# A change to a kernel

A Trainium2 kernel in Tile. Each change is traced through the code before it is run; then its result is given, and at the end why.

## The inputs

From the reference program:

~~~python
D_MODEL = 2048
BATCH = 1
SEQ = 256
DEPTH = 2
S5_WIDTH = D_MODEL // 2
S5_GROUP = 16
S5_GROUPS = S5_WIDTH // S5_GROUP
S5_STATE = 64
RET_WIDTH = D_MODEL // 2
RET_HEADS = 4
RET_HEAD_DIM = RET_WIDTH // RET_HEADS
RET_CHUNK = 128
RET_ROPE_THETA = 10000.0
EVEN_IN_WIDTH = S5_WIDTH + 4 * RET_WIDTH
ATT_HEADS = 16
ATT_KV_HEADS = 4
ATT_HEAD_DIM = D_MODEL // ATT_HEADS
ATT_GROUP = ATT_HEADS // ATT_KV_HEADS
ATT_WINDOW = 128
ATT_BLOCK = 128
ROPE_THETA = 500000.0
ROPE_DIM = ATT_HEAD_DIM // 4
ODD_IN_WIDTH = (ATT_HEADS + 2 * ATT_KV_HEADS) * ATT_HEAD_DIM
D_FF = 4 * D_MODEL
N_EVEN = (DEPTH + 1) // 2
N_ODD = DEPTH // 2
DEEPNORM_ALPHA = (2 * DEPTH) ** 0.25
DEEPNORM_BETA = (8 * DEPTH) ** -0.25
LN_EPS = 1e-5
HEAD_NORM_EPS = 1e-6
NEG_INF = -1e30
kernel_name = 'hybrid_s5_retention_swa_encoder'
F32 = jnp.float32
~~~

The reference program's inputs, by name, type and shape:

~~~text
x: float32 [1, 256, 2048]
ln_g: float32 [2, 2, 2048]
ln_b: float32 [2, 2, 2048]
mlp_w1: float32 [2, 2048, 8192]
mlp_w2: float32 [2, 8192, 2048]
even_w_in: float32 [1, 2048, 5120]
even_w_out: float32 [1, 2048, 2048]
s5_lambda_re: float32 [1, 2, 64, 64]
s5_lambda_im: float32 [1, 2, 64, 64]
s5_log_step: float32 [1, 2, 64]
s5_b_re: float32 [1, 2, 64, 64, 16]
s5_b_im: float32 [1, 2, 64, 64, 16]
s5_c_re: float32 [1, 2, 64, 16, 64]
s5_c_im: float32 [1, 2, 64, 16, 64]
s5_d: float32 [1, 64, 16]
s5_w_glu: float32 [1, 1024, 1024]
s5_b_glu: float32 [1, 1024]
ret_log_decay: float32 [1, 2, 4]
odd_w_in: float32 [1, 2048, 3072]
odd_w_out: float32 [1, 2048, 2048]
attn_sink: float32 [1, 16]
~~~

## The kernel

This version passes the check below. Parts that the changes do not touch are left out, as marked.

~~~python
import math
from contextlib import ExitStack
import numpy as np
import concourse.bass as bass
import concourse.bacc as bacc
import concourse.tile as tile
from concourse import mybir
from concourse.bass_utils import run_bass_kernel_spmd
F32 = mybir.dt.float32
F32R = mybir.dt.float32r
I32 = mybir.dt.int32
AF = mybir.ActivationFunctionType
ALU = mybir.AluOpType
AX = mybir.AxisListType
PSUM = bass.MemoryType.PSUM
DRAM = bass.MemoryType.DRAM
D = 2048
L = 256
FF = 8192
ALPHA = float(4.0 ** 0.25)
NG = FF // 1024
C_ID = 0
C_RC = 128
C_RS = C_RC + 256
C_DF = C_RS + 256
C_OC = C_DF + 512
C_OS = C_OC + 32
C_BAND = C_OS + 32
C_D16 = C_BAND + 512
C_END = C_D16 + 16
MAGIC = 12582912.0
LOG2E = 1.4426950408889634
LN2_HI = 0.693359375
LN2_LO = -2.12194440e-4
PI2_1 = 6.28125
PI2_2 = 0.0019350051879882812
PI2_3 = 2.0 * math.pi - PI2_1 - PI2_2
INV_2PI = 0.15915494309189535
def unit(d, q):
    return q // 4 * 32 + d * 16 + q % 4 * 4
class Trunk:
    def __init__(self, tc, I, out):
        self.tc = tc
        self.nc = tc.nc
        self.I = I
        self.out = out
    def ps(self):
        return self.pp.tile([128, 512], F32, name="ps", tag="ps")
    def tt(self, o, a, b, op):
        self.nc.vector.tensor_tensor(o, a, b, op=op)
    def mul(self, o, a, b):
        self.tt(o, a, b, ALU.mult)
    def add(self, o, a, b):
        self.tt(o, a, b, ALU.add)
    def sub(self, o, a, b):
        self.tt(o, a, b, ALU.subtract)
    def ts(self, o, a, s1, op0, s2=None, op1=None):
        if s2 is None:
            self.nc.vector.tensor_scalar(o, a, s1, None, op0=op0)
        else:
            self.nc.vector.tensor_scalar(o, a, s1, s2, op0=op0, op1=op1)
    def stt(self, o, a, s, b, op0, op1):
        self.nc.vector.scalar_tensor_tensor(o, a, s, b, op0=op0, op1=op1)
    def split(self, hi, lo, src):
        self.nc.scalar.copy(hi, src)
        self.sub(lo, src, hi.bitcast(F32))
    def rsqrt(self, out, v, eps, w):
        ve = self.sm.tile([128, w], F32, name="rs_ve", tag="rs_ve")
        self.ts(ve, v, eps, ALU.add)
        self.nc.gpsimd.tensor_tensor(out, ve, self.mhalf[:, 0:w], op=ALU.pow)
    def load(self, dst, src):
        with self.tc.issue_after(self.last):
            self.nc.sync.dma_start(dst, src)
    def weight_order(self):
        r4, r2 = range(4), range(2)
        o = [("even_w_in", n, kc) for n in (0, 1, 2, 4, 6, 8, 3, 5, 7, 9) for kc in r4]
        o += [("even_w_out", n, kc) for a in (0, 2) for kc in (2, 3) for n in (a, a + 1)]
        o += [("w_glu", n, kc) for n in r2 for kc in r2]
        o += [("even_w_out", n, kc) for n in r4 for kc in r2]
        for l in r2:
            if l == 1:
                o += [("odd_w_in", n, kc) for n in (4, 5, 0, 1, 2, 3) for kc in r4]
                o += [("odd_w_out", *x) for x in self.ODD_OUT] + [("odd_w_out", 3, kc) for kc in r4]
            for g in range(NG + 1):
                if g < NG:
                    o += [("mlp_w1", l, n, kc) for n in (2 * g, 2 * g + 1) for kc in r4]
                if g > 0:
                    o += [("mlp_w2", l, 2 * g - 2 + kc, n) for n in r4 for kc in r2]
        return o
    OA, B0, B1, B2 = 3, 16, 22, 32
    LG, KL, LB, AH, LP = 4, 3, 3, 3, 5
    S4, AS, AT, AO = 6, 0, 6, 8
    IN0, SCAN, OUT0 = 7, 9, 17
    TD, VD, KN, LM, LO, SY, LY, BB = 3, 6, 7, 9, 16, 18, 21, 14
    ODD_OUT = [(0, 0), (0, 1), (0, 2), (1, 0), (1, 1), (1, 2), (0, 3), (1, 3), (2, 0), (2, 1), (2, 2), (2, 3)]
    def weights(self, name, *idx):
        while len(self.wready) <= self.ahead and self.wnext < len(self.worder):
            nm, *ix = self.worder[self.wnext]
            self.wnext += 1
            src = self.I[nm]
            for i in ix:
                src = src[i]
            self.wready.append(((nm, *ix), self.wload(src)))
        key, (ws, self.after) = self.wready.pop(0)
        assert key == (name, *idx), (key, name, idx)
        return ws
    def wload(self, src):
        nc = self.nc
        raw = self.wp.tile([128, 4, 512], F32, name="wraw", tag="wraw")
        self.last = nc.sync.dma_start(raw, src).ins
        res = []
        for b in range(2):
            pool = self.wpools[self.wcount % len(self.wpools)]
            self.wcount += 1
            hi = pool.tile([128, 2, 512], F32R, name="whi", tag="whi")
            lo = pool.tile([128, 2, 512], F32R, name="wlo", tag="wlo")
            src = raw[:, 2 * b:2 * b + 2, :]
            c = nc.scalar.copy(hi, src).ins
            d = nc.vector.tensor_tensor(lo, src, hi.bitcast(F32), op=ALU.subtract).ins
            res += [(hi[:, 0, :], lo[:, 0, :]), (hi[:, 1, :], lo[:, 1, :])]
        return res, (c, d)
    def mm3(self, o, a, b, first, last):
        nc = self.nc
        (ah, al), (bh, bl) = a, b
        nc.tensor.matmul(o, lhsT=ah, rhs=bh, start=first, stop=False)
        nc.tensor.matmul(o, lhsT=ah, rhs=bl, start=False, stop=False)
        nc.tensor.matmul(o, lhsT=al, rhs=bh, start=False, stop=last)
    def at(self, tick, phase, fn):
        self.plan.setdefault((tick, phase), []).append(fn)
    def run_phase(self, phase):
        with ExitStack() as st:
            for k in range(2):
                if self.OA >> k & 1 and self.after:
                    st.enter_context(self.tc.issue_after(self.after[k]))
            for fn in self.plan.pop((self.t, phase), ()):
                fn()
    def pre(self):
        self.t += 1
        self.run_phase(0)
    def mid(self):
        self.run_phase(1)
    def post(self):
        self.run_phase(2)
    def gemm_n(self, lhs, seq, nk, wsrc, evac):
        pss, done = {}, {}
        for n, kc in seq:
            ws = self.weights(*wsrc(n, kc))
            self.pre()
            if n not in pss:
                pss[n], done[n] = [self.ps(), self.ps()], 0
            for kk in range(4):
                if kk == 2:
                    self.mid()
                for m in range(2):
                    self.mm3(pss[n][m], lhs(kc * 4 + kk, m), ws[kk],
                             done[n] == 0 and kk == 0, done[n] == nk - 1 and kk == 3)
            done[n] += 1
            self.post()
            if done[n] == nk:
                for m in range(2):
                    evac(n, m, pss[n][m])
    def gemm_ms(self, lhs, ns, nk, wsrc, evac):
        ws = {}
        for m in range(2):
            for n in ns:
                ps = self.ps()
                for kc in range(nk):
                    if m == 0:
                        ws[n, kc] = self.weights(*wsrc(n, kc))
                    self.pre()
                    for kk in range(4):
                        if kk == 2:
                            self.mid()
                        self.mm3(ps, lhs(kc * 4 + kk, m), ws[n, kc][kk],
                                 kc == 0 and kk == 0, kc == nk - 1 and kk == 3)
                    self.post()
                evac(n, m, ps)
    def gemm_t(self, rhs, n, nk, wsrc, evac):
        nc = self.nc
        pss = [self.ps().rearrange("p (a b) -> p a b", a=2) for _ in range(2)]
        for kc in range(nk):
            ws = self.weights(*wsrc(n, kc))
            self.pre()
            for kk in range(4):
# ... lines 185 to 189 left out
                for f in range(4):
                    c = slice(f * 128, f * 128 + 128)
                    o = pss[f // 2][:, f % 2, :]
                    nc.tensor.matmul(o, lhsT=wh[:, c], rhs=xh, start=(k == 0 and f % 2 == 0), stop=False)
                    nc.tensor.matmul(o, lhsT=wh[:, c], rhs=xl, start=False, stop=False)
                    nc.tensor.matmul(o, lhsT=wl[:, c], rhs=xh, start=False,
                                     stop=(k == 4 * nk - 1 and f % 2 == 1))
            self.post()
        for t in range(2):
            evac(n, t, pss[t])
    def new_xT(self):
        self.xh = [self.gp.tile([128, 8, 256], F32R, name="xh", tag="s8") for _ in range(2)]
        self.xl = [self.gp.tile([128, 8, 256], F32R, name="xl", tag="s8") for _ in range(2)]
    def xT_chunk(self, src, m, c):
        ps = self.ps()
        for j in range(4):
            self.nc.tensor.transpose(ps[:, j * 128:(j + 1) * 128], src[:, j * 128:(j + 1) * 128], self.ident)
        ps = ps.rearrange("p (a b) -> p a b", a=4)
        k0 = (c % 2) * 4
        t = slice(m * 128, m * 128 + 128)
        self.split(self.xh[c // 2][:, k0:k0 + 4, t], self.xl[c // 2][:, k0:k0 + 4, t], ps)
    def x_lhs(self, k, m):
        t = slice(m * 128, m * 128 + 128)
        return self.xh[k // 8][:, k % 8, t], self.xl[k // 8][:, k % 8, t]
    def x_rhs(self, k):
        return self.xh[k // 8][:, k % 8, :], self.xl[k // 8][:, k % 8, :]
    def ln_params(self, pool, tags, l, i, final=False):
        def rows():
            self.lng = pool.tile([128, D], F32, name="lng", tag=tags[0])
            self.load(self.lng, self.I["ln_g"][l, i].partition_broadcast(128))
            self.lnb = pool.tile([128, D], F32, name="lnb", tag=tags[1])
            self.load(self.lnb, self.I["ln_b"][l, i].partition_broadcast(128))
        self.ln_rows = rows
        if final:
            rows()
            return
        self.lnT = self.sm.tile([128, 2, 16], F32, name="lnT", tag="lnT")
        self.load(self.lnT, self.I["ln_T"][l, i])
    def ln_stats(self, m, c):
        if c == 0:
            self.st[m] = self.sm.tile([128, 4, 6], F32, name="st", tag="st")
        self.nc.vector.bn_stats(self.st[m][:, c, :], self.acc[:, m, c * 512:(c + 1) * 512])
    def ln_chunk(self, m, c, mv, rstd):
        nc = self.nc
        ps = self.ps()
        for j in range(4):
            k = c * 4 + j
            nc.tensor.transpose(ps[:, j * 128:(j + 1) * 128], self.acc[:, m, k * 128:(k + 1) * 128], self.ident)
        v = self.scr[0].tile([128, 4, 128], F32, name="lnv", tag=self.scr[1])
        for j in range(4):
# ... lines 240 to 245 left out
    def ln_gain(self, m, c):
        cs = slice(c * 512, (c + 1) * 512)
        a = self.acc[:, m, cs]
        self.mul(a, a, self.lng[:, cs])
        self.add(a, a, self.lnb[:, cs])
    def ln_apply(self, m, final=False, later=0):
        nc = self.nc
        mv = self.sm.tile([128, 2], F32, name="mv", tag="mv")
        nc.vector.bn_aggr(mv, self.st[m].rearrange("p a b -> p (a b)"))
        rstd = self.sm.tile([128, 1], F32, name="rstd", tag="rstd")
# ... lines 256 to 270 left out
    def evac_acc(self, m, n, ps, alpha):
        a = self.acc[:, m, n * 512:(n + 1) * 512]
        if alpha:
            self.stt(a, a, ALPHA, ps, ALU.mult, ALU.add)
        else:
            self.add(a, ps, a)
    def mlp(self, l, hp, final):
        nc = self.nc
        def up(g):
            hh = hp.tile([128, 8, 256], F32R, name="hh", tag="hh")
            hl = hp.tile([128, 8, 256], F32R, name="hl", tag="hl")
            def sq(ps):
                r = hp.tile([128, 512], F32, name="r", tag="r")
                s = hp.tile([128, 512], F32, name="s", tag="s")
                nc.scalar.activation(r, ps, AF.Relu)
                nc.gpsimd.tensor_tensor(s, r, r, op=ALU.mult)
                return s
            def evac_t(n, t, ps):
                s = sq(ps.rearrange("p a b -> p (a b)")).rearrange("p (a b) -> p a b", a=2)
                f = (n % 2) * 4 + t * 2
                self.split(hh[:, f:f + 2, :], hl[:, f:f + 2, :], s)
            def evac_n(n, m, ps):
                s = sq(ps)
                def tr():
                    pt = self.ps()
                    for i in range(4):
                        nc.tensor.transpose(pt[:, i * 128:(i + 1) * 128], s[:, i * 128:(i + 1) * 128], self.ident)
                    t = slice(m * 128, m * 128 + 128)
                    self.split(hh[:, 0:4, t], hl[:, 0:4, t], pt.rearrange("p (a b) -> p a b", a=4))
                self.at(self.t + 2, 0, tr)
# ... lines 301 to 310 left out
            def lhs(k, m):
                t = slice(m * 128, m * 128 + 128)
                return hh[:, k, t], hl[:, k, t]
            def evac(n, m, ps):
                self.evac_acc(m, n, ps, g == 0)
                if last:
                    self.ln_stats(m, n)
                    if n == 3:
                        self.ln_apply(m, final, self.LG)
# ... lines 320 to 325 left out
        for g in range(NG):
            H = up(g)
# ... lines 328 to 334 left out
    def s5_tmp(self, nm):
        i = ("ex_x", "ex_n", "ex_r", "ex_q", "ex_s", "step", "y", "em1", "mag", "th").index(nm)
        if self.tmps[i // 4] is None:
            self.tmps[i // 4] = self.ep.tile([128, 4, 64], F32, name="tmps", tag="s1")
        return self.tmps[i // 4][:, i % 4, :]
    def s5_expm1(self, x, out_e=None, out_m1=None):
        t = self.s5_tmp
        xc, n, r, q, s = t("ex_x"), t("ex_n"), t("ex_r"), t("ex_q"), t("ex_s")
        self.ts(xc, x, -88.1, ALU.max, 88.7, ALU.min)
        self.ts(n, xc, LOG2E, ALU.mult, MAGIC, ALU.add)
        self.ts(n, n, MAGIC, ALU.subtract)
# ... lines 346 to 357 left out
    def cmul(self, o, x, y, t):
        (o_r, o_i), (x_r, x_i), (y_r, y_i) = o, x, y
        self.mul(t[0], x_r, y_r)
        self.mul(t[1], x_i, y_i)
        self.sub(o_r, t[0], t[1])
        self.mul(t[0], x_r, y_i)
        self.mul(t[1], x_i, y_r)
        self.add(o_i, t[0], t[1])
    def s5_params(self):
        nc = self.nc
        ep = self.ep
        t = self.s5_tmp
        lam = ep.tile([128, 3, 64], F32, name="lam", tag="s1")
# ... lines 371 to 402 left out
        self.pw = ep.tile([128, 3, 9, 64], F32, name="pw", tag="pw")
# ... lines 404 to 406 left out
        self.add(pw[:, 0, 1, :], mag, cm1)
        nc.vector.tensor_copy(pw[:, 1, 1, :], sn)
        yield
        nr, ni = em1, sn
        self.add(nr, em1, cm1)
        den, t1, t2 = t("ex_r"), t("ex_x"), t("ex_n")
        self.mul(t1, lr, lr)
        self.mul(t2, li, li)
        self.add(den, t1, t2)
        nc.vector.reciprocal(den, den)
        self.z = ep.tile([128, 2, 64], F32, name="z", tag="s1")
        self.mul(t1, nr, lr)
        self.mul(t2, ni, li)
        self.add(t1, t1, t2)
        self.mul(self.z[:, 0, :], t1, den)
        self.mul(t1, ni, lr)
        self.mul(t2, nr, li)
        self.sub(t1, t1, t2)
        self.mul(self.z[:, 1, :], t1, den)
        yield
        for base, lo, cnt in ((1, 2, 1), (2, 3, 2), (4, 5, 4)):
            tt = [ep.tile([128, cnt, 64], F32, name=f"pwt{i}", tag="s1") for i in range(2)]
            o = tuple(pw[:, r, lo:lo + cnt, :] for r in range(2))
            x = tuple(pw[:, r, 1:1 + cnt, :] for r in range(2))
            b = tuple(pw[:, r, base, :].unsqueeze(1).to_broadcast([128, cnt, 64]) for r in range(2))
            self.cmul(o, x, b, tt)
        self.a8 = ep.tile([128, 2, 2, 64], F32, name="a8", tag="a8")
        nc.scalar.copy(self.a8[:, 0, 0, :], pw[:, 0, 8, :])
        nc.scalar.copy(self.a8[:, 1, 1, :], pw[:, 0, 8, :])
        nc.scalar.copy(self.a8[:, 0, 1, :], pw[:, 1, 8, :])
        nc.scalar.mul(self.a8[:, 1, 0, :], pw[:, 1, 8, :], -1.0)
        self.add(pw[:, 2], pw[:, 0], pw[:, 1])
        self.sub(pw[:, 1], pw[:, 1], pw[:, 0])
        yield
    def s5_bbar(self):
        b = self.b_in
        self.bb = bb = self.gp.tile([128, 2, 64, 16], F32, name="bb", tag="s8")
        for h in range(4):
            cs = slice(16 * h, 16 * h + 16)
            tt = [self.ep.tile([128, 16, 16], F32, name=f"bbt{i}", tag="s2") for i in range(2)]
            z = tuple(self.z[:, r, cs].unsqueeze(2).to_broadcast([128, 16, 16]) for r in range(2))
            self.cmul((bb[:, 0, cs], bb[:, 1, cs]), (b[:, 0, cs], b[:, 1, cs]), z, tt)
            yield
    def s5_pow(self, r, c0, k0, rev):
        a = self.pw[:, r, k0:k0 + 8, c0:c0 + 4]
        if rev:
            a = a[:, ::-1, :]
        return a.rearrange("p k q -> p q k").unsqueeze(3).to_broadcast([128, 4, 8, 16])
    def s5_prod(self, o, x, c0, k0, rev, conj):
        ep = self.ep
        sm = self.sm.tile([128, 4, 16], F32, name="xs", tag="xs", bufs=1)
        self.add(sm, x[:, 0], x[:, 1])
        t = [ep.tile([128, 4, 8, 16], F32, name=f"xt{i}", tag="s2") for i in range(2)]
        xb = [a.unsqueeze(2).to_broadcast([128, 4, 8, 16]) for a in (x[:, 0], x[:, 1], sm)]
        re, dif, tot = (self.s5_pow(r, c0, k0, rev) for r in range(3))
        f = lambda a: a.rearrange("p a b c -> p (a b c)")
        o0, o1 = (o[:, r].rearrange("p a b -> p (a b)") for r in range(2))
        k1 = o[:, 1].rearrange("p q (s c) -> p q s c", s=8)
        self.mul(k1, re, xb[2])
        self.mul(t[0], tot, xb[1])
        self.sub(o0, o1, f(t[0]))
        self.mul(t[1], dif, xb[0])
        if conj:
            self.stt(o1, o1, -1.0, f(t[1]), ALU.mult, ALU.subtract)
        else:
            self.add(o1, o1, f(t[1]))
    def s5_in(self, d, q, tick, vtick):
        nc, ep = self.nc, self.ep
        c0 = unit(d, q)
        st = {}
        def make():
            st["F"] = Fm = ep.tile([128, 2, 4, 128], F32, name="Fm", tag="s4")
            self.s5_prod(Fm, self.bb[:, :, c0:c0 + 4], c0, 1, d == 0, False)
        def trans():
            st["T"] = FT = ep.tile([128, 8, 128], F32, name="FT", tag="s4")
            for r in range(2):
                ps = self.ps()
                for i in range(4):
                    nc.tensor.transpose(ps[:, i * 128:(i + 1) * 128], st["F"][:, r, i, :], self.ident)
                nc.scalar.copy(FT[:, r * 4:r * 4 + 4, :], ps.rearrange("p (a b) -> p a b", a=4))
        def state():
            V = self.ps()
            for r in range(2):
                for i in range(4):
                    g = (q * 4 + i) * 2
                    j = r * 4 + i
                    nc.tensor.matmul(V[:, j * 64:(j + 1) * 64], lhsT=st["T"][:, j, :],
                                     rhs=self.U[:, g:g + 2, :].rearrange("p a b -> p (a b)"), start=True, stop=True)
            V = V.rearrange("p (r i g j) -> p r i g j", r=2, i=4, g=2)
            for h in range(2):
                src = V[h * 64:(h + 1) * 64, :, :, h, :]
                if d == 1:
                    src = src[:, :, :, ::-1]
                nc.scalar.copy(self.G[h * 64:(h + 1) * 64, :, c0:c0 + 4, :], src)
        self.at(tick, 0, make)
        self.at(tick + self.TD // 3, self.TD % 3, trans)
        self.at(tick + self.VD // 3, self.VD % 3, state)
    def s5_scan(self, half, j0, j1):
        ep = self.ep
        ps = slice(32 * half, 32 * half + 32)
        a8 = self.a8[:, :, :, ps]
        G = self.G[:, :, ps, :]
        for j in range(j0, j1):
            t = ep.tile([128, 2, 2, 32], F32, name="sc1", tag="sc1")
            p = G[:, :, :, j - 1].unsqueeze(2).to_broadcast([128, 2, 2, 32])
            self.mul(t, p, a8)
            for x in range(2):
                self.add(G[:, :, :, j], G[:, :, :, j], t[:, x])
    def s5_out(self, q, tick):
        nc, ep = self.nc, self.ep
        st = {"E": [None, None], "c": [None, None]}
        def load_c(d):
            st["c"][d] = c = ep.tile([128, 2, 4, 16], F32, name="c", tag="s1")
            self.load(c, self.I["s5_c"][:, :, unit(d, q):unit(d, q) + 4])
        def make(d):
            c0 = unit(d, q)
            st["E"][d] = Em = ep.tile([128, 2, 4, 128], F32, name="Em", tag="s4")
            self.s5_prod(Em, st["c"][d], c0, 0, d == 1, True)
        def stage(d):
            c0 = unit(d, q)
            S = self.stg[d]
            for h in range(2):
                hs = slice(h * 64, (h + 1) * 64)
                kb = (0 if d == 0 else 64) + 16 * h
                nc.scalar.copy(S[hs, :, :, kb:kb + 16], self.bb[hs, :, c0:c0 + 4])
                yb = (32 if d == 0 else 0) + 32 * h
                if d == 0:
                    nc.scalar.copy(S[hs, :, :, yb + 1:yb + 32], self.G[hs, :, c0:c0 + 4, 0:31])
                else:
                    nc.scalar.copy(S[hs, :, :, yb:yb + 31], self.G[hs, :, c0:c0 + 4, 30::-1])
        def mm(d):
            if d == 0:
                st["YK"] = self.ps()
            YK, S = st["YK"], self.stg[d]
            for i in range(4):
                for r in range(2):
                    w = 128 if d == 0 and r == 0 else 96
                    nc.tensor.matmul(YK[:, i * 128 + 32 * d:i * 128 + 32 * d + w],
                                     lhsT=st["E"][d][:, r, i, :], rhs=S[:, r, i, 0:w],
                                     start=(d == 0 and i == 0 and r == 0),
                                     stop=(d == 1 and i == 3 and r == 1))
            if d == 1:
                YK = YK.rearrange("p (i x) -> p i x", i=4)
                st["KT"] = KT = ep.tile([128, 2, 4, 32], F32, name="KT", tag="s1")
                for e in range(2):
                    nc.scalar.copy(KT[:, e], YK[:, :, 96 * e:96 * e + 32])
                st["y1"] = y1 = ep.tile([128, 4, 64], F32, name="y1", tag="s1")
                nc.scalar.copy(y1, YK[:, :, 32:96])
        def kern():
            kt = self.ps()
            for d in range(2):
                nc.tensor.transpose(kt[:, d * 128:(d + 1) * 128],
                                    st["KT"][:, d].rearrange("p a b -> p (a b)"), self.ident)
            kc = ep.tile([128, 240], F32, name="kc", tag="s1")
            nc.scalar.copy(kc[:, 0:128], kt[:, 128:256])
            nc.scalar.copy(kc[:, 128:240], kt[:, 16:128])
            mid = kc[:, 112:128]
            self.add(mid, kt[:, 0:16], mid)
            self.stt(mid, self.d16, self.s5d[:, q:q + 1], mid, ALU.mult, ALU.add)
            st["kd"] = kd = self.dp.tile([128, 240], F32, name="kd", tag="kd", bufs=3)
            nc.gpsimd.dma_start(kd, kc)
        def load_m():
            st["M"] = Mt = ep.tile([128, 8, 128], F32, name="Mt", tag="s4")
            kv = st["kd"].rearrange("(g c) x -> c g x", g=8)
            for s in range(8):
                nc.gpsimd.dma_start(Mt[16 * s:16 * s + 16], kv[:, :, (7 - s) * 16:(7 - s) * 16 + 128])
        def local():
            yl = self.ps()
            for g in range(8):
                nc.tensor.matmul(yl[:, g * 32:(g + 1) * 32], lhsT=st["M"][:, g, :], rhs=self.U[:, q * 8 + g, :],
                                 start=True, stop=True)
            yv = ep.tile([128, 256], F32, name="yv", tag="s1")
            self.add(yv, yl[:, 0:256], st["y1"].rearrange("p a b -> p (a b)"))
            nc.scalar.activation(yv, yv, AF.Gelu_apprx_tanh)
            st["yv"] = yv
        def store_y():
            yv = st["yv"]
            st["yd"] = yd = self.dp.tile([128, 256], F32, name="yd", tag="yd", bufs=3)
            ydv = yd.rearrange("(g c) (t j) -> t c g j", g=8, t=8)
            for t in range(8):
                nc.sync.dma_start(ydv[t], yv[16 * t:16 * t + 16].rearrange("p (g j) -> p g j", g=8))
        def load_y():
            if q == 0:
                self.yg = self.gp.tile([128, 8, 256], F32, name="yg", tag="s8")
            nc.gpsimd.dma_start(self.yg[:, q, :], st["yd"])
        for d in range(2):
            self.at(tick + d - 1, 0, lambda d=d: load_c(d))
            self.at(tick + d, 0, lambda d=d: (make(d), stage(d)))
            self.at(tick + d, 2, lambda d=d: mm(d))
        for d, fn in ((self.KN, kern), (self.LM, load_m), (self.LO, local), (self.SY, store_y), (self.LY, load_y)):
            self.at(tick + d // 3, d % 3, fn)
    def s5_load_u(self, half):
        nc = self.nc
        if half == 0:
            self.U = self.gp.tile([128, 64, 32], F32, name="U", tag="s8")
        uv = self.u_dr[half].rearrange("(g c) (s j) -> s c g j", c=16, s=8)
        for s in range(8):
            nc.sync.dma_start(self.U[16 * s:16 * s + 16, 32 * half:32 * half + 32, :], uv[s])
    def s5_plan(self, t0):
        nc, ep = self.nc, self.ep
        def start():
            self.G = self.gp.tile([128, 2, 64, 32], F32, name="G", tag="s16")
            self.stg = []
            for d in range(2):
                S = ep.tile([128, 2, 4, 128 - 32 * d], F32, name=f"stg{d}", tag=f"stg{d}")
                nc.gpsimd.memset(S, 0.0)
                self.stg.append(S)
        self.at(t0, 0, start)
        i = 0
        for half in range(2):
            for d in range(2):
                for q in range(4 * half, 4 * half + 4):
                    self.s5_in(d, q, t0 + i, t0 + i + 1)
                    i += 1
        for half in range(2):
            a = t0 + 8 * half + self.SCAN
            for k in range(8):
                self.at(a + k, 0, lambda half=half, k=k: self.s5_scan(half, max(1, 4 * k), 4 * k + 4))
        e0 = t0 + self.OUT0
        for q in range(8):
            self.s5_out(q, e0 + 2 * q)
    def glu_in(self, c):
        if c == 0:
            self.yh = self.gp.tile([128, 8, 256], F32R, name="yh", tag="s8")
            self.yl = self.gp.tile([128, 8, 256], F32R, name="yl", tag="s8")
        cs = slice(2 * c, 2 * c + 2)
        self.split(self.yh[:, cs, :], self.yl[:, cs, :], self.yg[:, cs, :])
    def glu(self):
        nc, ep, gp = self.nc, self.ep, self.gp
        self.sh = gp.tile([128, 8, 256], F32R, name="sh", tag="s8")
        self.sl = gp.tile([128, 8, 256], F32R, name="sl", tag="s8")
        def evac(n, t, ps):
            f = n * 4 + t * 2
            sg = ep.tile([128, 2, 256], F32, name="sg", tag="s2")
            p = ep.tile([128, 2, 256], F32, name="sp", tag="s2")
            for i in range(2):
                nc.scalar.activation(sg[:, i, :], ps[:, i, :], AF.Sigmoid, bias=self.bglu[:, f + i:f + i + 1])
                self.mul(p[:, i, :].rearrange("p (j t) -> p t j", t=8),
                         sg[:, i, :].rearrange("p (t j) -> p t j", t=8),
                         self.yg[:, f + i, :].rearrange("p (t j) -> p t j", t=8))
            self.split(self.sh[:, f:f + 2, :], self.sl[:, f:f + 2, :], p)
        for n in range(2):
            self.gemm_t(lambda k: (self.yh[:, k, :], self.yl[:, k, :]), n, 2,
                        lambda n, kc: ("w_glu", n, kc), evac)
    def ret_rot(self, ps, m, dst, scale):
        nc, ep = self.nc, self.ep
        v = lambda a: a.rearrange("p (h x d) -> p h x d", h=2, x=2)
        cos = self.rc[:, 0, m, :].unsqueeze(1).to_broadcast([128, 4, 128])
        sin = self.rc[:, 1, m, :].unsqueeze(1).to_broadcast([128, 4, 128])
        t1 = ep.tile([128, 512], F32, name="rt1", tag="s2")
        t2 = ep.tile([128, 512], F32, name="rt2", tag="s2")
        w = lambda a: a.rearrange("p (x d) -> p x d", x=4)
        self.mul(w(t1), w(ps), cos)
        self.mul(w(t2), w(ps), sin)
        o = ep.tile([128, 512], F32, name="ro", tag="s2")
        self.sub(v(o)[:, :, 0, :], v(t1)[:, :, 0, :], v(t2)[:, :, 1, :])
        self.add(v(o)[:, :, 1, :], v(t1)[:, :, 1, :], v(t2)[:, :, 0, :])
        def tr():
            pt = self.ps()
            for i in range(4):
                nc.tensor.transpose(pt[:, i * 128:(i + 1) * 128], o[:, i * 128:(i + 1) * 128], self.ident)
            nc.scalar.mul(dst[:, :, m * 128:(m + 1) * 128], pt.rearrange("p (a b) -> p a b", a=4), scale)
        self.at(self.t + 1, 1 + m, tr)
    def ret_scores(self, hp, h, st):
        nc, ep = self.nc, self.ep
        hd = hp * 2 + h
        qT, kT = st["q"], st["k"]
        dt = ep.tile([128, 512], F32, name="dt", tag="s2")
        d2 = ep.tile([128, 512], F32, name="d2", tag="s2")
        nc.scalar.activation(dt, self.diff, AF.Relu, scale=self.lneg[:, hd:hd + 1])
        nc.scalar.activation(d2, self.diff, AF.Relu, scale=self.lg[:, 4 + hd:5 + hd])
        self.add(dt, dt, d2)
        nc.scalar.activation(dt, dt, AF.Exp, scale=-1.0)
        ps = self.ps().rearrange("p (a b) -> p a b", a=2)
        for jt in range(2):
            for x in range(2):
                nc.tensor.matmul(ps[:, jt, :], lhsT=kT[:, 2 * h + x, jt * 128:(jt + 1) * 128],
                                 rhs=qT[:, 2 * h + x, :], start=(x == 0), stop=(x == 1))
        st["P", h] = P = ep.tile([128, 2, 256], F32, name="P", tag="s2")
        self.mul(P, ps, dt.rearrange("p (a b) -> p a b", a=2))
    def ret_out(self, h, st):
        nc = self.nc
        P, v, gt, rt = st["P", h], st["v"], st["g"], st["r"]
        o = self.ps().rearrange("p (a b) -> p a b", a=2)
        for m in range(2):
            for jt in range(2):
                nc.tensor.matmul(o[:, m, :], lhsT=P[:, jt, m * 128:(m + 1) * 128],
                                 rhs=v[:, jt, h * 256:(h + 1) * 256], start=(jt == 0), stop=(jt == 1))
        mv = self.sm.tile([128, 2, 2], F32, name="hmv", tag="hmv")
        for m in range(2):
            s6 = self.sm.tile([128, 6], F32, name="hst", tag="hst")
            nc.vector.bn_stats(s6, o[:, m, :])
            nc.vector.bn_aggr(mv[:, m, :], s6)
        rstd = self.sm.tile([128, 2], F32, name="hrstd", tag="hrstd")
        self.rsqrt(rstd, mv[:, :, 1], 1e-6, 2)
        for m in range(2):
            r = rt[:, m, h * 256:(h + 1) * 256]
            self.stt(r, o[:, m, :], mv[:, m, 0:1], gt[:, m, h * 256:(h + 1) * 256], ALU.subtract, ALU.mult)
            self.ts(r, r, rstd[:, m:m + 1], ALU.mult)
    def ret_T(self, m, st):
        ps = self.ps()
        for i in range(4):
            self.nc.tensor.transpose(ps[:, i * 128:(i + 1) * 128], st["r"][:, m, i * 128:(i + 1) * 128], self.ident)
        t = slice(m * 128, m * 128 + 128)
        self.split(st["T"][:, 0, :, t], st["T"][:, 1, :, t], ps.rearrange("p (a b) -> p a b", a=4))
    def even(self):
        nc, I, at = self.nc, self.I, self.at
        with ExitStack() as st:
            ep = self.ep = Slab(st.enter_context(self.tc.tile_pool(name="even", bufs=1)),
                                {"s4": 9, "s2": 7, "s1": 8, "sc1": 2})
            dp = self.dp = st.enter_context(self.tc.tile_pool(name="evdram", bufs=1, space=DRAM))
            self.tmps = [None] * 3
# ... lines 719 to 722 left out
            def load_x(c):
                xs[c] = x = ep.tile([128, 2, 512], F32, name="x0", tag="s4")
                self.last = nc.sync.dma_start(
                    x, I["x"][:, c * 512:(c + 1) * 512].rearrange("(m p) f -> p m f", m=2)).ins
            def trans_x(c):
                for m in range(2):
                    self.xT_chunk(xs[c][:, m, :], m, c)
            def load_small():
                for nm, sz, src in (("s5d", 8, I["s5_d"]), ("bglu", 8, I["b_glu"]),
# ... lines 732 to 735 left out
                    small[nm] = ep.tile([128, sz], F32, name=nm, tag=nm)
# ... lines 737 to 739 left out
                lneg = ep.tile([128, 8], F32, name="lneg", tag="lneg")
# ... lines 741 to 752 left out
            def load_b():
                self.b_in = self.gp.tile([128, 2, 64, 16], F32, name="b", tag="s8")
                self.load(self.b_in, I["s5_b"])
            at(self.LB, 0, load_b)
            at(3, 0, load_small)
            bbar = self.s5_bbar()
            at(self.BB // 3, self.BB % 3, lambda: [None for _ in par])
            for h in range(4):
                d = (self.B0, self.B1, self.B2, self.B2 + 12)[h]
                at(d // 3, d % 3, lambda: next(bbar))
            self.u_dr = [dp.tile([512, 256], F32, name=f"u_dr{i}", tag=f"u_dr{i}") for i in range(2)]
            def evac_u(n, t, ps):
                u = ep.tile([128, 2, 8, 32], F32, name="u", tag="s2")
                for i in range(2):
                    nc.scalar.copy(u[:, i], ps[:, i, :].rearrange("p (j s) -> p s j", s=8))
                nc.gpsimd.dma_start(self.u_dr[n][t * 256:t * 256 + 256].rearrange("(i p) x -> p i x", i=2),
                                   u.rearrange("p i s j -> p i (s j)"))
            for half in range(2):
                at(4 + 4 * half, 0, lambda half=half: self.s5_load_u(half))
            self.s5_plan(self.IN0)
            for n in range(2):
                self.gemm_t(self.x_rhs, n, 4, lambda n, kc: ("even_w_in", n, kc), evac_u)
            rs = []
            for hp in range(2):
                R = {}
                rs.append(R)
                R["q"] = ep.tile([128, 4, 256], F32, name="qT", tag="s4")
                R["k"] = ep.tile([128, 4, 256], F32, name="kT", tag="s4")
                R["v"] = ep.tile([128, 2, 512], F32, name="v", tag="s4")
                R["g"] = ep.tile([128, 2, 512], F32, name="gt", tag="s4")
                evs = [lambda n, m, ps, R=R: self.ret_rot(ps, m, R["q"], 1.0),
                       lambda n, m, ps, R=R: self.ret_rot(ps, m, R["k"], 1.0 / 16.0),
                       lambda n, m, ps, R=R: nc.scalar.copy(R["v"][:, m, :], ps),
                       lambda n, m, ps, R=R: nc.scalar.activation(R["g"][:, m, :], ps, AF.Silu)]
                t = 8 + 16 * hp
                def alloc(R=R):
                    R["r"] = ep.tile([128, 2, 512], F32, name="rt", tag="s4")
                    R["T"] = self.gp.tile([128, 2, 4, 256], F32R, name="rr", tag="s8")
# ... lines 791 to 800 left out
            def load_xr():
                for m in range(2):
                    x = self.gp.tile([128, D], F32, name="xr", tag="s8")
                    self.load(x, I["x"][m * 128:(m + 1) * 128, :])
                    xr.append(x)
            at(self.t + 1, 0, load_xr)
            def r_lhs(k, m):
                t = slice(m * 128, m * 128 + 128)
                T = rs[k // 4 - 2]["T"]
                return T[:, 0, k % 4, t], T[:, 1, k % 4, t]
            def evac(n, m, ps):
                a = xr[m][:, n * 512:(n + 1) * 512]
                self.stt(a, a, ALPHA, ps, ALU.mult, ALU.add)
            for c in range(4):
                at(max(self.t + 4 + c, 45 + c), 2, lambda c=c: self.glu_in(c))
            self.gemm_n(r_lhs, [(n, kc) for a in (0, 2) for kc in (2, 3) for n in (a, a + 1)], 2,
                        lambda n, kc: ("even_w_out", n, kc), evac)
# ... lines 818 to 823 left out
    def even_out(self, xr, hp):
        self.acc = self.gp.tile([128, 2, D], F32, name="acc", tag="s16")
        self.ln_params(hp, ("hh", "hl"), 0, 0)
        self.new_xT()
        def lhs(k, m):
            t = slice(m * 128, m * 128 + 128)
            return self.sh[:, k, t], self.sl[:, k, t]
        def evac(n, m, ps):
            cs = slice(n * 512, (n + 1) * 512)
            self.add(self.acc[:, m, cs], ps, xr[m][:, cs])
            self.ln_stats(m, n)
            if n == 3:
                self.ln_apply(m)
        src = lambda n, kc: ("even_w_out", n, kc)
        self.gemm_n(lhs, [(n, kc) for n in range(2) for kc in range(2)], 2, src, evac)
        self.gemm_ms(lhs, [2, 3], 2, src, evac)
    def odd_rot(self, ps, m, o):
        ep = self.ep
        v = ps.rearrange("p (h d) -> p h d", h=4)
        self.nc.scalar.copy(o, v)
        t1 = ep.tile([128, 4, 32], F32, name="ot1", tag="s05")
        t2 = ep.tile([128, 4, 32], F32, name="ot2", tag="s05")
# ... lines 846 to 853 left out
    def odd_T(self, ps, m, dst, later=0):
        ep = self.ep
        o = ep.tile([128, 4, 128], F32, name="oro", tag="s2")
        self.odd_rot(ps, m, o)
        def tr():
            pt = self.ps()
            for i in range(4):
                self.nc.tensor.transpose(pt[:, i * 128:(i + 1) * 128], o[:, i, :], self.ident)
            t = slice(m * 128, m * 128 + 128)
            self.split(dst[0][:, :, t], dst[1][:, :, t], pt.rearrange("p (a b) -> p a b", a=4))
        self.at(self.t + 1 + later, m, tr)
    def odd_att(self, g, m, qT, kT, v, om, tick):
        nc, ep, sm = self.nc, self.ep, self.sm
        ms = slice(m * 128, m * 128 + 128)
        st = {}
        def scores():
            st["s"] = sc = ep.tile([128, 4, 256], F32, name="sc", tag="s4")
# ... lines 871 to 876 left out
            nm = sm.tile([128, 4], F32, name="nm", tag="nm")
            nc.vector.tensor_reduce(nm, sc, axis=AX.X, op=ALU.max)
            sk = self.sink[:, g * 4:g * 4 + 4]
            self.tt(nm, nm, sk, ALU.max)
            es = sm.tile([128, 4], F32, name="es", tag="es")
            self.sub(es, sk, nm)
            self.ts(nm, nm, -1.0, ALU.mult)
            den = sm.tile([128, 4], F32, name="den", tag="den")
# ... lines 885 to 891 left out
        def trans():
            st["p"] = pT = [ep.tile([128, 2, 512], F32R, name=f"pT{i}", tag="s4") for i in range(2)]
            for jt in range(2):
                ps = self.ps()
                for i in range(4):
                    nc.tensor.transpose(ps[:, i * 128:(i + 1) * 128], st["s"][:, i, jt * 128:(jt + 1) * 128], self.ident)
                self.split(pT[0][:, jt, :], pT[1][:, jt, :], ps)
        def outp():
            ps = self.ps()
            for jt in range(2):
                self.mm3(ps, [x[:, jt, g * 128:(g + 1) * 128] for x in v], [x[:, jt, :] for x in st["p"]],
                         jt == 0, jt == 1)
            self.split(om[:, 0, :, ms], om[:, 1, :, ms], ps.rearrange("p (a b) -> p a b", a=4))
        for d, fn in ((self.AS, scores), (self.AT, trans), (self.AO, outp)):
            self.at(tick + d // 3, d % 3, fn)
    def odd(self):
        nc, I = self.nc, self.I
        mix = []
        with ExitStack() as st:
            ep = self.ep = Slab(st.enter_context(self.tc.tile_pool(name="odd", bufs=1)),
                                {"s4": self.S4, "s2": 3, "s05": 4})
            self.scr = (ep, "s2")
            kT = [ep.tile([128, 4, 256], F32R, name=f"kT{i}", tag=f"kT{i}") for i in range(2)]
            src = lambda n, kc: ("odd_w_in", n, kc)
            def consts():
                oc = ep.tile([128, 64], F32, name="oc", tag="oc")
                self.load(oc, I["cst"][:, C_OC:C_OC + 64])
                self.oc = oc.rearrange("p (a b c) -> p a b c", a=2, b=2)
                self.band = ep.tile([128, 2, 256], F32, name="band", tag="band")
                self.load(self.band.rearrange("p a b -> p (a b)"), I["cst"][:, C_BAND:C_BAND + 512])
                self.sink = ep.tile([128, 16], F32, name="sink", tag="sink")
                self.load(self.sink, I["attn_sink"].partition_broadcast(128))
# ... lines 924 to 926 left out
            v = self.gp.tile([128, 2, 2, 512], F32R, name="v", tag="s8")
            v = [v[:, 0], v[:, 1]]
            self.gemm_n(self.x_lhs, k4(5), 4, src, lambda n, m, ps: self.split(v[0][:, m, :], v[1][:, m, :], ps))
            for g in range(4):
                qT = [ep.tile([128, 4, 256], F32R, name=f"qT{i}", tag="s4") for i in range(2)]
# ... lines 932 to 934 left out
                def alloc(om=om):
                    om[0] = self.gp.tile([128, 2, 4, 256], F32R, name="om", tag="s8")
# ... lines 937 to 941 left out
    def odd_out(self, mix, hp):
        def lhs(k, m):
            t = slice(m * 128, m * 128 + 128)
            om = mix[k // 4][0]
            return om[:, 0, k % 4, t], om[:, 1, k % 4, t]
        def evac(n, m, ps):
            self.evac_acc(m, n, ps, True)
            self.ln_stats(m, n)
            if n == 3:
                self.ln_apply(m)
        src = lambda n, kc: ("odd_w_out", n, kc)
# ... lines 953 to 958 left out
    def run(self):
        nc, tc = self.nc, self.tc
        self.st = [None, None]
        self.plan = {}
        self.t = -1
        self.after = None
        self.worder, self.wnext, self.wready, self.ahead = self.weight_order(), 0, [], 1
        with ExitStack() as st:
            e = st.enter_context
            cp = e(tc.tile_pool(name="const", bufs=1))
            self.sm = e(tc.tile_pool(name="small", bufs=2))
            self.wp = e(tc.tile_pool(name="wraw", bufs=2))
            wa = e(tc.tile_pool(name="wa", bufs=4))
            self.wpools = [wa]
            self.wcount = 0
            self.gp = Slab(e(tc.tile_pool(name="glob", bufs=1)), {"s8": 8, "s16": 1})
            self.pp = e(tc.tile_pool(name="pp", bufs=8, space=PSUM))
            self.ident = cp.tile([128, 128], F32, name="ident")
            nc.sync.dma_start(self.ident, self.I["cst"][:, C_ID:C_ID + 128])
            self.mhalf = cp.tile([128, 2], F32, name="mhalf")
            nc.vector.memset(self.mhalf, -0.5)
            xr = self.even()
            self.wpools.append(e(tc.tile_pool(name="wb", bufs=4)))
            self.ahead = self.AH
            with tc.tile_pool(name="mlp0", bufs=2) as hp:
# ... lines 984 to 987 left out
            with tc.tile_pool(name="mlp1", bufs=2) as hp:
                self.scr = (hp, "r")
                self.odd_out(mix, hp)
                self.mlp(1, hp, True)
class Slab:
    def __init__(self, pool, bufs):
        self.pool, self.bufs = pool, bufs
    def tile(self, shape, dtype, name, tag, bufs=None):
        return self.pool.tile(shape, dtype, name=name, tag=tag, bufs=bufs or self.bufs.get(tag, 1))
def const_table():
# ... lines 998 to 1000 left out
    pos = np.arange(L, dtype=f)
    def cs(half, theta):
        inv = (f(1.0) / (f(theta) ** (np.arange(half, dtype=f) / f(half)))).astype(f)
        ang = (pos[:, None] * inv[None, :]).astype(f)
        return np.cos(ang).astype(f), np.sin(ang).astype(f)
    def lay(a):
        return a.reshape(2, 128, -1).transpose(1, 0, 2).reshape(128, -1)
# ... lines 1008 to 1018 left out
    cst[:, C_D16:C_D16 + 16] = np.tile(np.eye(16, dtype=f), (8, 1))
    return cst
def chunks(w):
    K, N = w.shape
    return np.ascontiguousarray(w.reshape(K // 512, 4, 128, N // 512, 512).transpose(3, 0, 2, 1, 4))
def lay_out(a):
    def gp(v):
        r = v.reshape(2, 2, 16, 2, 64, *v.shape[3:])
        r = np.moveaxis(r, (3, 4, 1), (0, 1, 2))
        return r.reshape(128, 64, *v.shape[3:])
# ... lines 1029 to 1053 left out
def kernel(**inputs):
    arrays = lay_out({k: np.asarray(v) for k, v in inputs.items()})
    nc = bacc.Bacc("TRN2", target_bir_lowering=False, num_devices=1)
    I = {k: nc.dram_tensor(f"in_{k}_dram", v.shape, mybir.dt.from_np(v.dtype), kind="ExternalInput").ap()
         for k, v in arrays.items()}
    out = nc.dram_tensor("out_0_dram", (L, D), F32, kind="ExternalOutput").ap()
    with tile.TileContext(nc) as tc:
        Trunk(tc, I, out).run()
    r = run_bass_kernel_spmd(nc, [{f"in_{k}_dram": v for k, v in arrays.items()}], core_ids=[0])
    return r.results[0]["out_0_dram"].reshape(1, L, D)
~~~

## The check

Each version is built for the chip and then run in the instruction-level simulator with its race detector on. The run must end, and the outputs must be finite and agree with the reference within bounds. A version can fail by a data race, a semaphore race, a deadlock, NaN or inf, wrong values, a read of memory that it has not written, or a refusal by the build. The simulator fills memory that was never written with NaN and refuses most reads of bytes that still belong to an earlier tile. Tile gives a tile its slot at its first write; tiles of one tag take their slots in the order in which the code first writes them, while other ready work may be reordered; a deadlock over slots is found when the kernel is built.

## Change 1, to the kernel above

~~~diff
--- before.py
+++ after.py
@@ -91,7 +91,7 @@
     LG, KL, LB, AH, LP = 4, 3, 3, 3, 5
     S4, AS, AT, AO = 6, 0, 6, 8
     IN0, SCAN, OUT0 = 7, 9, 17
-    TD, VD, KN, LM, LO, SY, LY, BB = 3, 6, 7, 9, 16, 18, 21, 14
+    TD, VD, WD, KN, LM, LO, TO, SY, LY, BB = 3, 6, 7, 7, 9, 15, 16, 18, 21, 14
     ODD_OUT = [(0, 0), (0, 1), (0, 2), (1, 0), (1, 1), (1, 2), (0, 3), (1, 3), (2, 0), (2, 1), (2, 2), (2, 3)]
     def weights(self, name, *idx):
         while len(self.wready) <= self.ahead and self.wnext < len(self.worder):
@@ -485,22 +485,28 @@
                     nc.tensor.transpose(ps[:, i * 128:(i + 1) * 128], st["F"][:, r, i, :], self.ident)
                 nc.scalar.copy(FT[:, r * 4:r * 4 + 4, :], ps.rearrange("p (a b) -> p a b", a=4))
         def state():
-            V = self.ps()
+            ps = self.ps()
+            V = ps[:, 0:256].rearrange("p (r h n) -> p r h n", r=2, h=2)
+            FT = st["T"].rearrange("p (r i) x -> p r i x", r=2)
+            for h in range(2):
+                for i in range(4):
+                    nc.tensor.matmul(V[32 * i:32 * i + 32, :, h, :],
+                                     lhsT=self.U[:, (q * 4 + i) * 2 + h, :],
+                                     rhs=FT[:, :, i, h * 64:(h + 1) * 64], start=True, stop=True)
+            st["V"] = Vs = ep.tile([128, 2, 2, 64], F32, name="Vs", tag="s1")
+            nc.scalar.copy(Vs.rearrange("p r h n -> p (r h n)"), ps[:, 0:256])
+        def turn():
+            ps = self.ps()
             for r in range(2):
-                for i in range(4):
-                    g = (q * 4 + i) * 2
-                    j = r * 4 + i
-                    nc.tensor.matmul(V[:, j * 64:(j + 1) * 64], lhsT=st["T"][:, j, :],
-                                     rhs=self.U[:, g:g + 2, :].rearrange("p a b -> p (a b)"), start=True, stop=True)
-            V = V.rearrange("p (r i g j) -> p r i g j", r=2, i=4, g=2)
-            for h in range(2):
-                src = V[h * 64:(h + 1) * 64, :, :, h, :]
-                if d == 1:
-                    src = src[:, :, :, ::-1]
-                nc.scalar.copy(self.G[h * 64:(h + 1) * 64, :, c0:c0 + 4, :], src)
+                nc.tensor.transpose(ps[:, r * 128:(r + 1) * 128], st["V"][:, r].rearrange("p h n -> p (h n)"), self.ident)
+            src = ps[:, 0:256].rearrange("p (r i j) -> p r i j", r=2, i=4)
+            if d == 1:
+                src = src[:, :, :, ::-1]
+            nc.scalar.copy(self.G[:, :, c0:c0 + 4, :], src)
         self.at(tick, 0, make)
         self.at(tick + self.TD // 3, self.TD % 3, trans)
         self.at(tick + self.VD // 3, self.VD % 3, state)
+        self.at(tick + self.WD // 3, self.WD % 3, turn)
     def s5_scan(self, half, j0, j1):
         ep = self.ep
         ps = slice(32 * half, 32 * half + 32)
@@ -573,8 +579,15 @@
         def local():
             yl = self.ps()
             for g in range(8):
-                nc.tensor.matmul(yl[:, g * 32:(g + 1) * 32], lhsT=st["M"][:, g, :], rhs=self.U[:, q * 8 + g, :],
-                                 start=True, stop=True)
+                a, i = g // 4, g % 4
+                nc.tensor.matmul(yl[32 * i:32 * i + 32, a * 128:(a + 1) * 128], lhsT=self.U[:, q * 8 + g, :],
+                                 rhs=st["M"][:, g, :], start=True, stop=True)
+            st["yl"] = ys = ep.tile([128, 256], F32, name="ys", tag="s1")
+            nc.scalar.copy(ys, yl[:, 0:256])
+        def total():
+            yl = self.ps()
+            for a in range(2):
+                nc.tensor.transpose(yl[:, a * 128:(a + 1) * 128], st["yl"][:, a * 128:(a + 1) * 128], self.ident)
             yv = ep.tile([128, 256], F32, name="yv", tag="s1")
             self.add(yv, yl[:, 0:256], st["y1"].rearrange("p a b -> p (a b)"))
             nc.scalar.activation(yv, yv, AF.Gelu_apprx_tanh)
@@ -593,7 +606,7 @@
             self.at(tick + d - 1, 0, lambda d=d: load_c(d))
             self.at(tick + d, 0, lambda d=d: (make(d), stage(d)))
             self.at(tick + d, 2, lambda d=d: mm(d))
-        for d, fn in ((self.KN, kern), (self.LM, load_m), (self.LO, local), (self.SY, store_y), (self.LY, load_y)):
+        for d, fn in ((self.KN, kern), (self.LM, load_m), (self.LO, local), (self.TO, total), (self.SY, store_y), (self.LY, load_y)):
             self.at(tick + d // 3, d % 3, fn)
     def s5_load_u(self, half):
         nc = self.nc
~~~

### Trace

1. The diff, hunk by hunk.
 - Constants: `WD = 7` and `TO = 16` are new, and `LO` goes from 16 to 15. `TD`, `VD`, `KN`, `LM`, `SY`, `LY` and `BB` keep their values. `IN0, SCAN, OUT0 = 7, 9, 17` is not altered.
 - `state`: the operands of the matmuls are swapped. The PSUM output is `[32, 2, 64]` at partition `32 * i`. A new SBUF tile `Vs` (tag s1) takes the copy.
 - `turn`: new. Two transposes of `Vs` go into a fresh `ps`, and the ScalarE copy into `self.G` moves here. It is planned at `WD`.
 - `local`: operands swapped, output in 32-partition groups, new SBUF tile `ys` (tag s1).
 - `total`: new. It transposes `ys`, then adds `y1` and applies Gelu as before.
 - The list of planned functions gains `(self.TO, total)`.

2. Is the swapped `state` product the same one? The stationary operand `self.U[:, (q * 4 + i) * 2 + h, :]` is `[128, 32]`. The moving operand `FT[:, :, i, h * 64:(h + 1) * 64]` is `[128, 2, 64]`, so N = 128. The output is `[32 (j), r, n]` at partitions 32i, columns r*128 + h*64 + n. For i = 0, h = 0 that is partitions 0 to 31, and for i = 3, h = 1 it is partitions 96 to 127. Over all i and h, all 128 partitions and 256 columns are written, as the copy of `ps[:, 0:256]` needs. The old code kept only entries where the group index g equals h, and this one computes exactly those. The product is right.

3. Does `start=True` at h = 1 destroy h = 0? The Trainium skill's PSUM page says the flag clears bits, not data, over the bank and the written quadrants. The columns of h = 0 and h = 1 are disjoint and neither group accumulates further, so nothing is lost. Different column tiles may share a bank on disjoint partitions, and the row tile is the same full K = 128. The TensorE page lists 0/32/64/96 as output start partitions, so the positions are legal there.

4. Is the layout after `turn` right? `Vs[:, r]` is `[(i j), (h n)]`. Its transpose is `[(h n), (i j)]`, placed at columns r*128. The view `(r i j)` with i = 4 gives j = 32, matching `G[:, :, c0:c0 + 4, :]` of shape `[128, 2, 4, 32]`. The reversal for d = 1 acts on j, as before. The layout is correct.

5. Are the values of `local` and `total` right? Group g = 4a + i writes partitions 32i and columns a*128. After the transpose, `yl[(t c), a*128 + i*32 + j]` equals column g*32 + j, the old layout. `M` is loaded at offset 9 and read at 15, and `ys` is written at 15 and read at 16. `y1` is written at 5 and read at 16, and `yv` is stored at 18. These close.

6. Does tag s1 overflow its 8 slots? In thirds of a tick, with one q every 6, `y1` lives 5 to 16 (at most two), `KT` 5 to 7, `c` at most two, and `kc`, `ys`, `yv` and `Vs` about one each. They do not all coincide, and the early `tmps` are done by tick 4. Both new tiles are 256 fp32 = 1 KiB, the size of `yv`, so the slot does not grow. PSUM gains only short-lived `ps` tiles. No cycle appears here.

7. Who reads `G`, and is each write still ahead of it in the code? The write moved from `self.at(tick + self.VD // 3, self.VD % 3, state)` to `self.at(tick + self.WD // 3, self.WD % 3, turn)`. VD = 6 gives tick + 2, phase 0. WD = 7 gives tick + 2, phase 1.
 - First trip, half 0: t0 = 7, i = 0 (d = 0, q = 0) has tick 7, and its `turn` is at (9, 1).
 - Middle, i = 4 (d = 1, q = 0): tick 11, `turn` at (13, 1).
 - Last, i = 7 (d = 1, q = 3): tick 14, `state` at (16, 0), `turn` at (16, 1).
 - Scan of half 0: a = 7 + 0 + 9 = 16, so k = 0 runs at (16, 0).
 Formerly the last `state` was in the same list (16, 0), ahead of the scan because all `s5_in` calls precede the scan's `at` calls. Now the scan is emitted in `pre`, phase 0, and `turn` comes only in `mid`, phase 1.

8. Does the scan at (16, 0) touch the late columns? `s5_scan(0, 1, 4)` takes `ps = slice(0, 32)` and at j = 1 reads `G[:, :, 0:32, 0]`. `unit(1, 3)` = 0 + 16 + 12 = 28, so columns 28 to 31 are written only by the late `turn`. The scan reads j = 0 there, and then reads and adds to j = 1, 2 and 3, before that write. `start` only allocates `G`, with no memset. Tag `s16` of `glob` has one slot, and `G` is its first printed tenant; `acc` comes later. Those bytes have never been written.

9. Could the scheduler run `turn` first? Dependencies are traced in code order, so the scan's read has no producer for columns 28 to 31, and `turn` becomes a write after that read and must wait for it. The order is fixed on every schedule.
 Half 1 repeats it: i = 15 has tick 22, `turn` at (24, 1), and the scan at 7 + 8 + 9 = 24, phase 0, reads columns 60 to 63.
 `turn` would later overwrite j = 0 to 3 with unscanned values, so the NaN in `G` would be replaced, yet the recurrence of j = 1 to 3 would be missing.

10. Weighing. The arithmetic of both swaps, the slots and the PSUM flags hold. The certain fault is the first scan step of each half, which reads four state columns of `G` one phase before `turn` writes them. The simulator meets the unwritten bytes at the multiply for j = 1. The NaN product and the missing recurrence are its consequences and would come after. The forecast is a failure by a read of memory that was never written.

Verdict before the run: it reads memory that it has not written, or goes out of bounds (chance of passing: 3 in 100).

### Result

The version read memory that it had not written, or went out of bounds.

~~~text
RuntimeError: Attempt to read data for sbuf tensor G_743 (id: 88) accessed memory that's partially uninitialized
~~~

## Trying a fix

Steps 7 and 8 found this fault: the uninitialized reads of `G_743` are those of `s5_scan` at (16, 0), before the last `turn` at (16, 1). Planning the scans in phase 1 puts them behind that `turn` in its own list, for both halves.

~~~diff
--- before.py
+++ after.py
@@ -635,5 +635,5 @@
             a = t0 + 8 * half + self.SCAN
             for k in range(8):
-                self.at(a + k, 0, lambda half=half, k=k: self.s5_scan(half, max(1, 4 * k), 4 * k + 4))
+                self.at(a + k, 1, lambda half=half, k=k: self.s5_scan(half, max(1, 4 * k), 4 * k + 4))
         e0 = t0 + self.OUT0
         for q in range(8):
~~~

All `s5_in` calls precede the scans' `at` calls, so `turn` runs first at (16, 1) and (24, 1). The scans end at (23, 1) and (31, 1), ahead of the first `stage` reads of each half at (24, 0) and (32, 0). No tile is added. What remains is a fault in `local` or `total`, which the first message could have hidden; their layouts recount correctly, so a pass is expected. Chance of passing: 90 in 100.

The patched version passed the check.

The patch cures the fault: the check passes, the first scan of each half now follows its last `turn`, and the swapped products and new tiles stay; it was not run on a chip. It gives up one phase of slack, from three to two, between the last scan and `stage`. By the code, `SCAN` at 10 would serve too, untested: the last scan would then share (24, 0) with `stage`, registered ahead of it.

## Why change 1 failed

The rule is from the code: order of emission fixes which write a read depends on, and within one list the order of the `at` calls decides. In the passing kernel `state` and the scan shared a list, and the `s5_in` calls register first; that order was the only guard.

On a chip (not run) the code gives wrong values too: the late `turn` would overwrite j = 0 to 3 with unscanned values, and later steps would build on them.

The trace in hindsight. The forecast was right, by the real cause. Steps 7 and 8 decided it, and both hold. The result bears out step 8's belief that nothing had written those bytes of `G`, which rested on the printed part of `even`. Step 6's remark that `tmps` are done by tick 4 leans on partly left-out lines and leaves out `z`, also of tag s1; the patched version, which keeps the new tiles, settles that the slots suffice. It also settles the swapped products and the 32-partition outputs as far as the check goes.

To carry over. When a change moves a write to a later (tick, phase), compare the new place of each unit's write with that of every reader of the same bytes; where the two share one list, the order of the `at` calls decides.
